# A change to a kernel

A Trainium2 kernel in Tile. Each change is traced through the code before it is run; then its result is given, and at the end why.

## The inputs

From the reference program:

~~~python
D_MODEL = 2048
BATCH = 1
SEQ = 512
DEPTH = 1
D_MIX = D_MODEL
D_RNN = D_MIX // 2
RNN_BLOCKS = 16
RNN_BLOCK = D_RNN // RNN_BLOCKS
CONV_WIDTH = 4
LRU_C = 8.0
MLA_HEADS = 8
QK_NOPE = 128
QK_ROPE = 64
V_HEAD = 128
D_ATT = MLA_HEADS * V_HEAD
Q_LORA = 512
KV_LORA = 512
ROPE_THETA = 10000.0
Q_BLOCK = 128
EPS = 1e-6
IN_SPLITS = (D_RNN, D_RNN, Q_LORA, KV_LORA, QK_ROPE, D_ATT)
D_IN = D_RNN + D_RNN + Q_LORA + KV_LORA + QK_ROPE + D_ATT
ADA_SCALE = 0.5
PLE_DIM = 256
A_HEADS = 16
A_KV_GROUPS = 4
A_REP = A_HEADS // A_KV_GROUPS
HEAD_DIM = 64
A_WIDTH = A_HEADS * HEAD_DIM
A_KV_WIDTH = A_KV_GROUPS * HEAD_DIM
CMP_LEN = 32
CMP_STRIDE = 16
CMP_RATIO = CMP_LEN // CMP_STRIDE
SEL_BLOCK = 64
SEL_TOP_N = 16
WINDOW = 512
FORCE_BONUS = 1000.0
B_WIDTH = D_MODEL // 2
B_GROUPS = 8
B_GROUP_DIM = B_WIDTH // B_GROUPS
B_CHUNK = 128
N_BRANCHES = 2
NEG = -1e30
IN_WIDTH = int(sum(IN_SPLITS_2))
SPLIT_IDX = [int(c) for c in np.cumsum(IN_SPLITS_2)[:-1]]
def setup_inputs(seed=0):
    out = dict(first_inputs(seed))
    for name, value in second_inputs(seed + 1).items():
        if name != "x":
            out[name + "_2"] = value
    return out
def setup_inputs(seed=0):
    import zlib
    import numpy as np
    out = dict(_drawn_inputs(seed))
    spreads = {}
    factors = {'b_ada': 5.397,
     'conv_b': 8.0,
     'b_rg_a': 64.0,
     'b_rg_x': 58.193,
     'q_a_norm': 8.0,
     'w_uq': 3.67,
     'kv_a_norm': 8.0,
     'q_norm_nope': 8.0,
     'q_norm_rope': 8.0,
     'k_norm_nope': 8.0,
     'k_norm_rope': 8.0,
     'norm_g_2': 2.845,
     'cmp_pe_k_2': 8.0,
     'cmp_w1_k_2': 4.585,
     'cmp_w2_k_2': 4.825,
     'cmp_pe_v_2': 28.473,
     'ln_v_g_2': 8.0,
     'ln_v_b_2': 32.836,
     'sgu_b_2': 6.259}
    for name, (base, spread) in spreads.items():
        noise = np.random.default_rng([zlib.crc32(name.encode()), seed]).standard_normal(out[name].shape)
        drawn = base * np.exp(spread * noise) if base else spread * noise
        out[name] = __import__('jax').numpy.asarray(drawn.astype(out[name].dtype))
    for name, factor in factors.items():
        out[name] = (out[name] * factor).astype(out[name].dtype)
    return out
~~~

## The kernel

This version passes the check below. Parts that the changes do not touch are left out, as marked.

~~~python
from contextlib import ExitStack
import numpy as np
import concourse.bass as bass
import concourse.tile as tile
from concourse import mybir
F32 = mybir.dt.float32
F32R = mybir.dt.float32r
I32 = mybir.dt.int32
AF = mybir.ActivationFunctionType
OP = mybir.AluOpType
AX = mybir.AxisListType
S = 512
D = 2048
TB = S // 128
KT = D // 128
EPS = 1e-6
NSLOT = 78
NW = 10
LD = 4
LS = 3
ADALD0 = 16
ADALD = 4
POOL = (1, 4, 7, 10, 13)
POOL0 = (1, 3, 6, 9)
# ... lines 25 to 32 stand in the diff
NEG = -1e30
FILL = (2, 3, 3, 3, 5)
WIDTH = 2
BACKLOG = 4.0
SLACK = 0.0
def consts():
    p = np.arange(128)
    c = np.zeros((128, 672), np.float32)
    c[:, 0:128] = np.eye(128)
    c[:, 128:256] = np.where(p[:, None] >= p[None, :], 0.0, NEG)
    c[:, 256:384] = p[:, None] >= p[None, :]
    t = np.arange(TB)[None, :, None] * 128 + p[:, None, None]
    end = np.arange(32) * 16 + 31
    ok = (t >= end[None, None, :]) & (np.arange(32) < 31)
    c[:, 384:512] = np.where(ok, 0.0, NEG).reshape(128, 128)
    c[:, 512:640] = ok.reshape(128, 128)
    c[:, 640:672] = (1.0 / (np.float32(10000.0) ** (np.arange(0, 64, 2, dtype=np.float32) / np.float32(64.0))))[None]
# ... lines 50 to 63 left out
ROWS = (("b_ada", 48), ("conv_w", 32), ("conv_b", 8), ("b_rg_a", 8), ("b_rg_x", 8), ("lam", 8), ("qa", 4), ("kva", 4),
# ... lines 65 to 70 left out
def layout(inputs):
# ... lines 72 to 75 left out
    rows = np.concatenate([a.pop(names[n]).reshape(c, 128) for n, c in ROWS])
    a["cols"] = rows.T
    a["xT"] = a.pop("x")[0].T
    a["pT"] = a.pop("p_2")[0, 0].T
    a["pos"] = a.pop("positions")[0].reshape(TB, 128).T
    a.update(consts())
    return {k: np.ascontiguousarray(v) for k, v in a.items()}
class Clock:
    def __init__(self):
        self.t = dict(PE=0.0, V=0.0, A=0.0, G=0.0, Q=0.0, pipe=0.0)
# ... lines 86 to 109 left out
class Sides:
# ... lines 111 to 113 left out
    def enqueue(self, g):
        self.queue.append(g)
# ... lines 116 to 127 left out
    def admit(self):
        wide = sum(1 for e in self.active if e[1])
        while self.queue and wide < self.width:
            self.spawn(self.queue.pop(0), True)
            wide += 1
    def pump(self):
        self.admit()
        t = self.clock.t
        for e in list(self.active):
            if max(t["V"], t["A"]) > t["PE"] + BACKLOG:
                return
            for n in range(STEPS):
                if n and not e[3]:
                    break
                if e not in self.active or max(t["V"], t["A"]) > t["PE"] + BACKLOG:
# ... lines 143 to 146 left out
    def until(self, done):
        while not done():
            self.advance(min(self.active, key=self.late))
    def drain(self):
        self.admit()
        while self.active:
            self.advance(min(self.active, key=self.late))
class Unit:
    def __init__(self, loads, shape, mm, pre=None, hold=1, half=False):
        self.loads, self.shape, self.mm, self.pre, self.hold, self.half = loads, shape, mm, pre, hold, half
        self.raw = self.hi = self.lo = None
def emit(ctx, tc, I, out, dbg=None, stop=None):
    nc = tc.nc
    V, A, T, G, Q = nc.vector, nc.scalar, nc.tensor, nc.gpsimd, nc.sync
    cp = ctx.enter_context(tc.tile_pool(name="cp", bufs=1))
# ... lines 162 to 167 left out
    def slot(shape, name, dt=F32):
        return sp.tile(shape, dt, name=name, tag="s", padded_shape=None)
    def wslot(shape, name, dt=F32):
        return wp.tile(shape, dt, name=name, tag="w")
    def bank(name="ps", shape=(128, 512)):
        return pp.tile(list(shape), F32, name=name, tag="p")
    def small(name, n=16):
        return mp.tile([128, n], F32, name=name, tag="m")
# ... lines 176 to 180 left out
    def f(ap):
        return ap.bitcast(F32)
# ... lines 183 to 188 left out
    def tt(o, a, b, op):
        V.tensor_tensor(o, a, b, op=op)
        clock.note("V", 0.07 + size(o) * 1.04e-3, [o], [a, b])
# ... lines 192 to 194 left out
    def ts(o, a, s1, s2, op0, op1=None):
        if op1 is None:
            V.tensor_scalar(o, a, s1, None, op0=op0)
        else:
            V.tensor_scalar(o, a, s1, s2, op0=op0, op1=op1)
        clock.note("V", 0.07 + per_lane(s1, s2) + size(o) * (1.04e-3 if psum(a) else 0.52e-3), [o], [a, s1, s2])
    def vcopy(o, a):
        V.tensor_copy(o, a)
        clock.note("V", 0.07 + size(o) * (1.04e-3 if psum(a) else 0.52e-3), [o], [a])
    def stt(o, a, s, b, op0, op1, **k):
        V.scalar_tensor_tensor(o, a, s, b, op0=op0, op1=op1, **k)
        clock.note("V", 0.07 + per_lane(s) + size(o) * 1.04e-3, [o, *k.values()], [a, s, b])
    def reduce(o, a, op, **k):
        V.tensor_reduce(o, a, AX.X, op, **k)
        clock.note("V", 0.07 + size(a) * 1.04e-3, [o], [a])
    def recip(o, a):
        V.reciprocal(o, a)
        clock.note("V", 0.07 + size(o) * 8e-3, [o], [a])
    def act(o, a, fn=AF.Identity, **k):
        A.activation(o, a, fn, **k)
        n = sum(isinstance(x, bass.AP) for x in k.values())
        clock.note("A", (0.05 if psum(a) else 0.095) + 0.093 * n + size(a) * 0.835e-3,
                   [o] + ([k["accum_out"]] if "accum_out" in k else []), [a, *k.values()])
    def mm(o, l, r, start, stop_):
        T.matmul(o, l, r, start=start, stop=stop_)
        clock.note("PE", max(0.107, size(r) * (0.419e-3 if r.dtype == F32R else 1.67e-3)), [o], [l, r])
    def tr(o, a, i):
        T.transpose(o, a, i)
        clock.note("PE", 0.112, [o], [a])
# ... lines 224 to 226 left out
    def split(src, hi, lo, scale=None):
        if scale is None:
            act(hi, src, AF.Copy)
            tt(lo, src, f(hi), OP.subtract)
        else:
            act(hi, src, AF.Identity, scale=scale)
            stt(lo, src, scale, f(hi), OP.mult, OP.subtract)
    def mm3(o, lh, ll, rh, rl, start=False, stop_=False):
        mm(o, lh, rh, start, False)
        mm(o, lh, rl, False, False)
        mm(o, ll, rh, False, stop_)
    def rsqrt(x, n, name="rs"):
        g = rsqrt_steps(x, n, name)
        while True:
# ... lines 241 to 244 left out
    def rsqrt_steps(x, n, name):
        y, t = small(name + "y"), small(name + "t")
# ... lines 247 to 258 left out
    cst = cp.tile([128, 672], F32, name="cst")
    dma("Q", cst, I["cst"])
    ident = cst[:, 0:128]
    tril = cst[:, 256:384]
    cmask = cst[:, 128:256]
    cmadd = cst[:, 384:512]
    cm01 = cst[:, 512:640]
    inv = cst[:, 640:672]
    praw = [slot([128, 512], f"praw{k}") for k in range(2)]
    for k in range(2):
        dma("Q", praw[k], I["pT"][k * 128:(k + 1) * 128, :])
    ccol = cp.tile([128, 16], F32, name="ccol")
    dma("A", ccol, I["c"][0].rearrange("(p k) -> p k", k=16))
    cols = cp.tile([128, NCOL], F32, name="cols")
    dma("A", cols, I["cols"])
    def col(name, i=0):
        r = WHERE[name]
# ... lines 276 to 281 stand in the diff
    ts(ccol, ccol, 0.5, None, OP.mult)
    modT = cp.tile([128, 48], F32, name="modT")
    sides = Sides(clock, WIDTH)
    spine = []
    ALL = slice(None)
    def wrows(w, k0, k1, c0, c1):
        return [((ALL, ALL), w[k0 * 128:k1 * 128, c0:c1].rearrange("(k p) n -> p k n", p=128))]
    pTh, pTl = [], []
    ple_d = [[dram(f"ple{b}_{c}") for c in range(4)] for b in range(TB)]
    def ple_prep():
        for k in range(2):
            h, l = slot([128, 512], f"pTh{k}", F32R), slot([128, 512], f"pTl{k}", F32R)
            split(praw[k], h, l)
            pTh.append(h)
            pTl.append(l)
    def ple_unit(c):
        def mmf(hi, lo):
            for b in range(TB):
                ps = bank("pple")
                t = slice(b * 128, (b + 1) * 128)
# ... lines 302 to 304 left out
                act(o, ps, AF.Copy)
# ... lines 306 to 316 left out
    def row_rsqrt(ssum, name, keep_cols=None):
        ps = bank("pn" + name)
        for b in range(TB):
            mm(ps[:, b:b + 1], ssum[:, b * 128:(b + 1) * 128], ones[:, 0:1], True, True)
        yield [ps]
        ms = small("ms" + name)
# ... lines 323 to 325 left out
        if keep_cols is not None:
            vcopy(keep_cols, r)
        yield [r]
        dg = slot([128, TB, 128], "dg")
        for b in range(TB):
            ts(dg[:, b, :], ident, r[:, b:b + 1], None, OP.mult)
        yield [dg]
        pr = bank("pR")
        for b in range(TB):
            mm(pr[:, b * 128:(b + 1) * 128], ones, dg[:, b, :], True, True)
        R = slot([128, 512], "R" + name)
        yield [pr]
        act(R, pr, AF.Copy)
# ... lines 339 to 360 left out
    def ada_dma(upto):
        while ada_next[0] < min(upto, KT * 8):
# ... lines 363 to 367 left out
    def ada_sum(accs, n):
        ps = bank("pada")
        for j in range(n):
            for i, a in enumerate(accs):
                mm(ps[:, j:j + 1], a[:, j * 128:(j + 1) * 128], ones[:, 0:1], i == 0, i == len(accs) - 1)
        return ps
    def ada_group(g):
        accs = [slot([128, 512], "aacc") for _ in range(2)]
        a3 = [a.rearrange("p (s n) -> p s n", s=2) for a in accs]
        for k in range(16):
            w = ada_raw.pop((g, k))
# ... lines 379 to 382 left out
            yield EAGER, [w]
            if k == 0:
                ts(a3[0], w, ccol[:, 0:1], None, OP.mult)
            elif k == 1:
                act(a3[1], w, AF.Identity, scale=ccol[:, 1:2])
            elif j:
                act(w, w, AF.Identity, scale=ccol[:, k:k + 1])
# ... lines 390 to 394 left out
        if g == 0:
            while "x" not in R_:
# ... lines 397 to 399 left out
        ps = ada_sum(accs, 4)
# ... lines 401 to 404 left out
        for k in (k0, k0 + 1):
            act(xT[k], xT[k], AF.Identity, scale=modT[:, 16 + k:17 + k], bias=modT[:, k:k + 1])
            hh[k] = slot([128, 512], f"hh{k}", F32R)
            hl[k] = slot([128, 512], f"hl{k}", F32R)
            act(hh[k], xT[k], AF.Copy)
            tt(hl[k], xT[k], f(hh[k]), OP.subtract)
# ... lines 411 to 416 left out
    def ada_until(g):
        while ada["done"] < g:
            x, e = ada["x"], ada["gen"]
            if x in sides.active and (ada["stuck"] or sides.late(x) <= max(sides.late(e), clock.t["V"]) + 0.3):
# ... lines 421 to 423 left out
    def ada_gate():
        ws = {}
        nxt = [0]
        def load(upto):
            while nxt[0] < min(upto, 64):
# ... lines 429 to 440 left out
        for c in range(4):
            accs = [slot([128, 512], "agacc") for _ in range(2)]
            for k in range(16):
                i = 16 * c + k
                w = ws.pop(i)
# ... lines 446 to 448 left out
                elif k == 1:
                    act(accs[1], w, AF.Identity, scale=ccol[:, 1:2])
                elif k % 2:
                    act(w, w, AF.Identity, scale=ccol[:, k:k + 1])
# ... lines 453 to 469 left out
    def early_unit(g, js=(0, 1)):
        def mmf(hi, lo):
            for n, j in enumerate(js):
                for jj in (2 * j, 2 * j + 1):
                    if g == 0:
                        early[jj] = bank("pearly")
                    for k in (2 * g, 2 * g + 1):
                        s = slice((2 * n + jj % 2) * 128, (2 * n + jj % 2 + 1) * 128)
                        mm3(early[jj], hi[:, k - 2 * g, s], lo[:, k - 2 * g, s], hh[k], hl[k], k == 0, k == KT - 1)
                        yield
                    if g == 7:
                        a = slot([128, 512], "early")
                        act(a, early[jj], AF.Copy)
# ... lines 483 to 486 left out
        loads = [((ALL, slice(n * 256, (n + 1) * 256)),
# ... lines 488 to 490 left out
    def part_unit(g, k0, k1, m0, c0, n, pre=None):
        def mmf(hi, lo):
            for j in range(n):
                ps = bank("pp1")
                for k in range(k0, k1):
                    s = slice(j * 128, (j + 1) * 128)
# ... lines 497 to 499 left out
                if g == 0:
                    acc1[m] = slot([128, 512], f"acc{m}")
                    act(acc1[m], ps, AF.Copy)
# ... lines 503 to 519 left out
    rgc = cp.tile([128, 48], F32, name="rgc")
    def rg_prep():
        for nm, w in (("a", I["w_rg_a"][0]), ("x", I["w_rg_x"][0])):
            for half in range(2):
                t = slot([128, 4, 128], f"bd{nm}{half}")
                V.memset(t, 0.0)
                for s in range(2):
                    src = w[half * 8:(half + 1) * 8].rearrange("(m s) i j -> s i m j", s=2)[s]
                    dma("G", t[s * 64:(s + 1) * 64, :, s * 64:(s + 1) * 64], src)
# ... lines 529 to 536 left out
        act(e, z, AF.Exp, scale=-1.0)
# ... lines 538 to 550 left out
    def rg(i, xr, gr):
        w = slot([128, 2, 2, 128], "bdw", F32R)
        for a, nm in enumerate("ax"):
            split(bd[nm, i // 4][:, i % 4, :], w[:, 0, a, :], w[:, 1, a, :])
# ... lines 555 to 563 left out
        act(xh, xc, AF.Copy)
        yield [xh]
        tt(xl, xc, f(xh), OP.subtract)
        yield [xl, w]
        pr, pi = bank("prg"), bank("pig")
# ... lines 569 to 572 left out
        act(la, pr, AF.Tanh, scale=0.5, bias=rgc[:, i:i + 1])
        act(ti, pi, AF.Tanh, scale=0.5, bias=rgc[:, 8 + i:9 + i])
# ... lines 575 to 579 left out
        act(e2, la, AF.Exp, scale=2.0)
        act(a, la, AF.Exp)
        yield
        act(la, la, AF.Tanh, scale=-1.0)
        tg = slot([128, 512], "tg")
        act(tg, gr, AF.Tanh, scale=0.5)
# ... lines 586 to 590 left out
        act(e2, e2, AF.Sqrt, scale=1.0 / 16)
        yield [e2]
        tt(ti, ti, e2, OP.mult)
        V.tensor_tensor_scan(la, a, ti, 0.0, op0=OP.mult, op1=OP.add)
        clock.note("V", 0.61, [la], [a, ti])
# ... lines 596 to 599 left out
        act(yrh[i], la, AF.Copy)
        yield [yrh[i]]
        tt(yrl[i], la, f(yrh[i]), OP.subtract)
# ... lines 603 to 605 left out
    def last_unit(m, c0, after, pre=None):
        def mmf(hi, lo):
            ps = bank("pp1")
# ... lines 609 to 611 left out
            a = acc1.pop(m)
# ... lines 613 to 616 left out
    def rg_start(i, xr, gr):
        sides.enqueue(rg(i, xr, gr))
# ... lines 619 to 623 left out
    def after_gr(i):
        def fn(a):
            rg_start(i, keep.pop(("xr", i)), a)
# ... lines 627 to 631 left out
    def silu2_gen(x):
        t = slot(list(x.shape), "tg")
        yield [x]
        act(t, x, AF.Tanh, scale=0.5)
# ... lines 636 to 650 left out
    def panel_units(w, c0, lh, ll, nk, n, kper, after, pre=None, whole=False):
# ... lines 652 to 654 left out
        def mk(u):
            def mmf(hi, lo):
                if u == 0:
                    st["ps"] = [bank("ppan") for _ in range(TB)]
                for b in range(TB):
                    t = slice(b * 128, (b + 1) * 128)
# ... lines 661 to 670 left out
    def whole_units(w, c0, lh, ll, nk, n, kper, after, pre):
        ws = {}
        nu = nk // kper
        def mk(u):
            def mmf(hi, lo):
# ... lines 676 to 678 left out
                for b in range(TB):
                    ps = bank("ppan")[:, :n]
# ... lines 681 to 692 left out
    def after_p(kind, o, n):
        def fn(b, ps):
# ... lines 695 to 697 left out
            if b % 2:
                act(store[b][:, o:o + n], ps[:, :n], AF.Copy)
            else:
                vcopy(store[b][:, o:o + n], ps[:, :n])
# ... lines 702 to 713 left out
    def rope_tables():
# ... lines 715 to 717 left out
        for j, nm in enumerate(("q_norm_rope", "k_norm_rope")):
            src = I[nm]
# ... lines 720 to 738 left out
        c2, s2 = co.rearrange("p b i -> p (b i)"), si.rearrange("p b i -> p (b i)")
# ... lines 740 to 766 left out
    def mla_prep(kind):
        src, g = (qc, "qa") if kind == "q" else (kvc, "kva")
        ss = small("mss")
        junk = slot([128, 512], "junk2")
        yield [src[b] for b in range(TB)]
# ... lines 772 to 803 left out
        ps = bank("pkr")
# ... lines 805 to 812 left out
    def attend(score, scale, gate, v, po, vd, first, last):
# ... lines 814 to 840 left out
        def norm(X, p, sm):
            for j, b, s in segs_(X, p):
                den = sm[:, 4 * j + 1:4 * j + 2]
# ... lines 844 to 848 left out
        XS = ((3,), (0, 2), (1,))
        ps = [sc(XS[0]), sc(XS[1]), None]
        sm = [small("sm") for _ in XS]
# ... lines 852 to 858 left out
        ps[2] = sc(XS[2])
# ... lines 860 to 873 left out
        def trans(J):
            pt_ = bank("pPT")
# ... lines 876 to 920 left out
    def after_kv(hp):
        def fn(b, ps):
# ... lines 923 to 929 left out
            for h in range(2):
                act(t["vh", h][:, b, :], p2[:, h, 128:256], AF.Copy)
            for h in range(2):
                vcopy(t["k", h][:, b, :], p2[:, h, 0:128])
                tt(t["vl", h][:, b, :], p2[:, h, 128:256], f(t["vh", h][:, b, :]), OP.subtract)
# ... lines 935 to 954 left out
    def to_channels(t, key, g):
        ps = bank("pqT")
        for b in range(TB):
            tr(ps[:, b * 128:(b + 1) * 128], t[key][:, b, :], ident)
        h, l = slot([128, 512], "qTh", F32R), slot([128, 512], "qTl", F32R)
        yield [ps]
        act(h, ps, AF.Identity, scale=col(g))
        yield [h]
        stt(l, ps, col(g), f(h), OP.mult, OP.subtract)
        t["T", key] = (h, l)
    def mla_q(hp, t):
        ss = small("hss")
        yield from head_stats(t, (("q", 0), ("q", 1), "r"), ss)
        r = rsqrt(ss[:, :16], 16, "hr")
        for i in range(2):
            gtt(t["q", i], t["q", i], r[:, 4 * i:4 * i + 4, None].to_broadcast([128, TB, 128]), OP.mult)
        yield
        x3 = t["r"].rearrange("p b n d -> p (b n) d")
        tt(x3, x3, r[:, 8:16, None].to_broadcast([128, 8, 64]), OP.mult)
# ... lines 974 to 979 left out
        ps = bank("pqr")
        for b in range(TB):
            tr(ps[:, b * 128:(b + 1) * 128], qr[:, b].rearrange("p n d -> p (n d)"), ident)
        yield [ps]
        for h in range(2):
            s = slice(h * 64, (h + 1) * 64)
            qa = slot([128, 512], "qrA", F32R)
            act(qa[s], ps[s], AF.Copy)
            t["R", h] = [qa, None]
        yield [t["R", 1][0]]
        for h in range(2):
            s = slice(h * 64, (h + 1) * 64)
            o = slice((1 - h) * 64, (2 - h) * 64)
            qa = t["R", h][0]
            ql = t["R", h][1] = slot([64, 512], "qrl", F32R)
            tt(ql, ps[s], f(qa[s]), OP.subtract)
            vcopy(qa[o], f(qa[s]))
    def mla_k(hp, t):
        ss = small("hss")
        yield from head_stats(t, (("k", 0), ("k", 1)), ss)
        r = rsqrt(ss[:, :8], 8, "hr")
        for i in range(2):
            gtt(t["k", i], t["k", i], r[:, 4 * i:4 * i + 4, None].to_broadcast([128, TB, 128]), OP.mult)
# ... lines 1003 to 1005 left out
        while ("R", 1) not in t or t["R", 1][1] is None or "kr" not in kst:
            yield
        for h in range(2):
            sides.enqueue(mla_head(2 * hp + h, h, t))
    def mla_head(hd, h, t):
# ... lines 1011 to 1017 left out
        def score(o, b):
            n = 128 * (b + 1)
            q = slice(b * 128, (b + 1) * 128)
            mm(o, qh[:, q], kh[:, :n], True, False)
            mm(o, qh[:, q], kl[:, :n], False, False)
            mm(o, ql[:, q], kh[:, :n], False, False)
            mm(o, qa[:, q], ka[:, :n], False, False)
            mm(o, qrl[:, q], ka[0:64, :n], False, True)
        po = bank("pO")
        def v(po_, j, ph, pl, first, last):
            mm3(po_[:, j * 128:], t["vh", h][:, j, :], t["vl", h][:, j, :], ph, pl, first, last)
        yield from attend(score, 192.0 ** -0.5, None, v, po, 128, True, True)
        yield [po, gz]
        y = slot([128, 512], "yatt")
        stt(y, po, 0.5, gz, OP.mult, OP.mult)
# ... lines 1033 to 1035 left out
        act(yah[hd], y, AF.Copy)
        yield [yah[hd]]
        tt(yal[hd], y, f(yah[hd]), OP.subtract)
# ... lines 1039 to 1047 left out
    def out_r(m):
# ... lines 1049 to 1053 left out
        def mmf(hi, lo):
            ps = bank("po1")
# ... lines 1056 to 1058 left out
            x = blk.pop(m)
# ... lines 1060 to 1068 left out
    def out_a(m):
# ... lines 1070 to 1076 left out
        def mmf(hi, lo):
            ps = bank("po1")
# ... lines 1079 to 1081 left out
            x1 = blk.pop(("p", m))
# ... lines 1083 to 1085 left out
            split(x1, h2h[m], h2l[m], cols[:, WHERE["normg"] + m:WHERE["normg"] + m + 1])
# ... lines 1087 to 1102 left out
    rs2 = cp.tile([128, TB], F32, name="rs2")
# ... lines 1104 to 1115 left out
    def bcast(src, n, off=0):
        return bass.AP(tensor=src.tensor, offset=src.offset + off, ap=[[0, 128], [1, n]])
    def ch_units(w, c0, n, after, pre=None, kt=KT, rhs=None):
        st = {}
        rh, rl = rhs or (h2h, h2l)
        def mk(u):
            def mmf(hi, lo):
                if u == 0:
                    st["ps"] = bank("pch")
# ... lines 1125 to 1134 left out
    def normed(ps, name, n=128, scale=None):
        x = slot([n, 512], name)
        if scale is None:
            tt(x, ps, R_["2"][:n], OP.mult)
        else:
            stt(x, ps, scale, R_["2"][:n], OP.mult, OP.mult)
# ... lines 1141 to 1148 left out
    def gelu2_gen(x, **k):
# ... lines 1150 to 1156 left out
        act(q, q, AF.Tanh, scale=c1)
        yield [q]
        stt(x, q, 1.0, x, OP.add, OP.mult, **k)
    def after_v(c):
        def fn(b, ps):
            if c == 0 and b == 0:
                vx["sum"] = small("lnsum")
                vx["left"] = 2 * TB
            x = vx[b, c] = slot([128, 512], "vx")
            act(x, ps, AF.Identity, scale=rs2[:, b:b + 1])
            sides.spawn(v_gelu(b, c))
        return fn
    def v_gelu(b, c):
        sm = vx["sum"]
        yield from gelu2_gen(vx[b, c], accum_out=sm[:, 2 * b + c:2 * b + c + 1])
# ... lines 1172 to 1174 left out
    def sgu_load():
        for half in range(2):
            w = vx["w", half] = slot([128, 4, 128], "sguw")
            dma("G", w, I["sgu_w_2"][0, half * 4:(half + 1) * 4].rearrange("g t s -> t g s"))
            for nm, src in (("g", "ln_v_g_2"), ("b", "ln_v_b_2")):
                t = vx[nm, half] = slot([128, 512], "ln")
                dma("G", t, bcast(I[src], 512, half * 512))
            t = vx["s", half] = slot([128, 4, 128], "sgub")
            dma("G", t, bcast(I["sgu_b_2"], 512, half * 512).rearrange("p (g t) -> p g t", g=4))
    def sgu():
        sm = vx["sum"]
        mu = small("lnmu")
        tt(mu[:, 0:4], sm[:, 0:8:2], sm[:, 1:8:2], OP.add)
        ts(mu[:, 0:4], mu[:, 0:4], -1.0 / 1024, None, OP.mult)
        yield
        for b in range(TB):
# ... lines 1191 to 1193 left out
            for c in range(2):
                q = slot([128, 512], "gq")
                act(q, vx[b, c], AF.Square, accum_out=sm[:, 8 + 2 * b + c:9 + 2 * b + c])
        yield [sm]
        va = small("lnva")
        tt(va[:, 0:4], sm[:, 8:16:2], sm[:, 9:16:2], OP.add)
# ... lines 1200 to 1202 left out
        for b in range(TB):
            for c in range(2):
                yield
                x = vx.pop((b, c))
# ... lines 1207 to 1210 left out
                act(vh[b, c], x, AF.Copy)
                yield [vh[b, c]]
                tt(vl[b, c], x, f(vh[b, c]), OP.subtract)
        for half in range(2):
            w = vx["w", half]
            tt(w, w, tril[:, None, :].to_broadcast([128, 4, 128]), OP.mult)
            yield [w]
            ps = bank("pwT")
            for g in range(4):
                tr(ps[:, g * 128:(g + 1) * 128], w[:, g, :], ident)
            wh, wl = slot([128, 4, 128], "wTh", F32R), slot([128, 4, 128], "wTl", F32R)
            p3 = ps.rearrange("p (g t) -> p g t", g=4)
            yield [ps]
            act(wh, p3, AF.Copy)
            yield [wh]
            tt(wl, p3, f(wh), OP.subtract)
            for g in range(4):
                yield [wl, vl[TB - 1, half]]
                ps = bank("psv")
                s = slice(g * 128, (g + 1) * 128)
# ... lines 1231 to 1235 left out
                tt(o, ps.rearrange("p (b t) -> p b t", b=TB),
                   vx["s", half][:, g:g + 1, :].to_broadcast([128, TB, 128]), OP.add)
# ... lines 1238 to 1243 left out
    rsc = cp.tile([128, 16], F32, name="rsc")
    gates = cp.tile([128, TB, 48], F32, name="gates")
    nk_ = {}
    kB = [[None, None], [None, None]]
    cmp_t = {}
    kc_ = {}
    def nsa_prep():
        P6 = slice(64, 70)
        rowt = nk_["rowt"] = slot([128, 512], "rowt")
        dma("G", rowt[P6], I["rws"][:, 0:512])
        dma("G", rsc[P6], I["rws"][:, 1152:1168])
# ... lines 1255 to 1259 left out
        for gi in range(2):
            for br in range(2):
                kB[gi][br] = slot([128, 512], "kB", F32R)
                act(kB[gi][br][P6], k[P6], AF.Copy)
        cmp_t["kB"] = cp.tile([128, 128], F32R, name="kcB")
        act(cmp_t["kB"][P6], c[P6], AF.Copy)
# ... lines 1266 to 1271 left out
    def compress(kind):
        while "sgu" not in done:
# ... lines 1274 to 1286 left out
        for g in range(4):
            e = slot([128, 264], "E")
            V.memset(e[:, 256:264], 0.0)
            src = kc_[kind, g // 2][(g % 2) * 64:(g % 2 + 1) * 64]
            sv = src.rearrange("p (m q) -> p q m", q=2)
            yield [src]
            for q in range(2):
                if q:
                    act(e[q * 64:(q + 1) * 64, 0:256], sv[:, q, :], AF.Copy)
                else:
                    vcopy(e[q * 64:(q + 1) * 64, 0:256], sv[:, q, :])
            E.append(e)
        yield w1r
        for q in range(4):
            w = slot([128, 4, 128], "w1s", F32R)
            src = w1r[q // 2][:, (q % 2) * 4:(q % 2) * 4 + 4, :]
            act(w[:, :, 0:64], src, AF.Copy)
            yield [w]
            tt(w[:, :, 64:128], src, f(w[:, :, 0:64]), OP.subtract)
            w1.append(w)
        w2h, w2l = slot([64, 64], "w2h", F32R), slot([64, 64], "w2l", F32R)
        act(w2h, w2r, AF.Copy)
        yield [w2h]
        tt(w2l, w2r, f(w2h), OP.subtract)
        hid = bank("phid")
        for c in range(4):
            a = slot([128, 4, 128], "cA")
            o, r0 = c // 2, (c % 2) * 4
            for g in range(4):
                ev = E[g].rearrange("p (n r) -> p r n", r=8)
                tt(a[:, :, g * 32:(g + 1) * 32], ev[:, r0:r0 + 4, o:o + 32],
                   pec[:, 4 * c:4 * c + 4, None].to_broadcast([128, 4, 32]), OP.add)
            ah, al = slot([128, 4, 128], "cAh", F32R), slot([128, 4, 128], "cAl", F32R)
            yield [a]
            act(ah, a, AF.Copy)
            yield [ah]
            tt(al, a, f(ah), OP.subtract)
            yield [al]
            for l in range(4):
                mm(hid[:, :128], w1[c][:, l, :], ah[:, l, :], c == 0 and l == 0, False)
                mm(hid[:, :128], w1[c][:, l, :], al[:, l, :], False, c == 3 and l == 3)
        yield [hid]
        hs, th = slot([64, 128], "hs"), slot([64, 128], "th")
        act(th, hid[64:128, :128], AF.Copy)
# ... lines 1331 to 1333 left out
        act(th, hs, AF.Tanh, scale=0.5)
        yield [th]
        stt(hs, th, 1.0, hs, OP.add, OP.mult)
        hh_, hl_ = slot([64, 128], "hTh", F32R), slot([64, 128], "hTl", F32R)
        yield [hs]
        split(hs, hh_, hl_, 0.5)
        yield [hl_]
        po = bank("pcmp")
        if kind == "k":
            mm3(po[:64, :128], w2h, w2l, hh_, hl_, True, True)
            ka = cp.tile([128, 128], F32R, name="kcA")
            yield [po]
            act(ka[0:64], po[:64, :128], AF.Copy)
            yield [ka]
            tt(ka[64:128], po[:64, :128], f(ka[0:64]), OP.subtract)
            vcopy(cmp_t["kB"][0:64], f(ka[0:64]))
            cmp_t["kA"] = ka
        else:
# ... lines 1352 to 1361 stand in the diff
        sides.spawn(gl_gen(x))
    def gl_gen(x):
        yield [x]
        ps = bank("pgl")
        for b in range(TB):
            tr(ps[:, b * 48:(b + 1) * 48], x[:, b * 128:(b + 1) * 128], ident[:48, :48])
        g2 = gates.rearrange("p b c -> p (b c)")
        yield [ps]
        act(g2, ps[:, :192], AF.Tanh, scale=0.5)
        yield [g2]
        ts(g2, g2, 0.5, 0.5, OP.mult, OP.add)
    for kind, c0 in (("k", 1024), ("v", 1280)):
        for t in range(2):
            spine += ch_units(w2, c0 + t * 128, 128, after_c(kind, t),
                              (lambda: sides.spawn(nsa_prep())) if kind == "k" and t == 0 else None)
    spine += ch_units(w2, 2560, 48, after_gl)
    kA, vS, qT, zA, oT = {}, {}, {}, {}, {}
    def after_k(gp, br):
        def fn(ps):
            sides.spawn(k_gen(gp, br, normed(ps, "kT")))
        return fn
    def k_gen(gp, br, x):
        yield [x]
        aa = []
        for gi in range(2):
            s = slice(gi * 64, gi * 64 + 64)
            a = slot([128, 512], "kA", F32R)
            act(a[s], x[s], AF.Copy)
            aa.append(a)
        yield aa
        for gi in range(2):
            s, o = slice(gi * 64, gi * 64 + 64), slice((1 - gi) * 64, (1 - gi) * 64 + 64)
# ... lines 1394 to 1399 stand in the diff
    def after_vv(gp, br):
        def fn(ps):
            sides.spawn(v_gen(gp, br, normed(ps, "vT")))
        return fn
    def v_gen(gp, br, x):
        yield [x]
        ps = bank("pvT")
        for b in range(TB):
            tr(ps[:, b * 128:(b + 1) * 128], x[:, b * 128:(b + 1) * 128], ident)
        vv = [slot([128, TB, 128], "vS", F32R) for _ in range(2)]
        p3 = ps.rearrange("p (b d) -> p b d", b=TB)
        yield [ps]
        for gi in range(2):
            act(vv[gi][:, :, 0:64], p3[:, :, gi * 64:gi * 64 + 64], AF.Copy)
        yield vv
        for gi in range(2):
            tt(vv[gi][:, :, 64:128], p3[:, :, gi * 64:gi * 64 + 64], f(vv[gi][:, :, 0:64]), OP.subtract)
        vS[gp, br] = vv
    def after_qq(t):
        def fn(ps):
            qT[t] = normed(ps, "qT", scale=0.125)
        return fn
    def after_za(t):
        def fn(ps):
            zA[t] = normed(ps, "za")
            sides.spawn(silu2_gen(zA[t]))
        return fn
    def start_heads(gp):
        def fn():
            if gp:
                sides.drain()
# ... lines 1431 to 1487 stand in the diff
            def score(out_, b):
                n = 128 * (b + 1)
                qs = slice(b * 128, (b + 1) * 128)
                mm(out_, qA[:, qs], a[:, :n], True, False)
                mm(out_, qB[:70, qs], bb[:70, :n], False, True)
            def v(po_, j, p_h, p_l, first, last):
                mm(po_[:, j * 128:], vv[:, j, :], p_h, first, False)
                mm(po_[:, j * 128:], vv[:, j, :], p_l, False, last)
            yield from attend(score, 1.0, lambda b: gates[:, b, (br + 1) * 16 + h:(br + 1) * 16 + h + 1], v, po, 64,
                              False, br == 1)
        yield [po]
        if t not in oT:
            oT[t] = slot([128, 512], "oT")
        x = oT[t]
        low = slot([64, 512], "low")
        act(low, po[64:128], AF.Copy)
        yield [low]
        tt(x[s], po[:64], low, OP.add)
        if ("half", t) in oT:
            show(f"nsa{t}", x)
            z = zA.pop(t)
# ... lines 1509 to 1514 left out
    def gp_units(gp):
        us = []
        for br, (ck, cv) in enumerate(((1536, 1792), (2048, 2304))):
            us += ch_units(w2, ck + gp * 128, 128, after_k(gp, br))
            us += ch_units(w2, cv + gp * 128, 128, after_vv(gp, br))
        for t in range(4 * gp, 4 * gp + 4):
            us += ch_units(w2, t * 128, 128, after_qq(t))
        for t in range(4 * gp, 4 * gp + 4):
# ... lines 1523 to 1537 left out
    def ob_gen(i, x):
        yield from silu2_gen(x)
        u = uzt.pop(i)
        sv = uzt.pop(("sv", i))
# ... lines 1542 to 1551 left out
    def mg_gen(m, x):
        yield [x]
        act(x, x, AF.Tanh, scale=0.5)
# ... lines 1555 to 1568 left out
    def load_up():
# ... lines 1570 to 1575 left out
        while len(done["ob"]) < 8:
# ... lines 1577 to 1579 left out
        for n, (_, oh, ol, i) in enumerate(lst):
            while n + 3 < 16 and n + 3 >= 8 and lst[n + 3][3] not in done["oa"]:
                yield
            x = raw.pop(n)
            h, l = slot([128, 512], "oh", F32R), slot([128, 512], "ol", F32R)
            yield [x]
            act(h, x, AF.Copy)
            yield [h]
            tt(l, x, f(h), OP.subtract)
# ... lines 1589 to 1608 left out
    def after_up(j, m):
        def fn(ps):
            t = sg[j, m]
            stt(t, t, 1.0, ps, OP.add, OP.mult)
            if j == 0:
                tt(t, t, sg.pop((1, m)), OP.add)
                mgh[m], mgl[m] = slot([128, 512], f"mgh{m}", F32R), slot([128, 512], f"mgl{m}", F32R)
                split(sg.pop((0, m)), mgh[m], mgl[m], 0.5)
# ... lines 1617 to 1633 left out
    def after_o2(m):
        def fn(ps):
            x = xl.pop(m)
# ... lines 1637 to 1639 left out
            split(x, x2h[m], x2l[m])
            sides.spawn(x2_gen(m, x))
        return fn
    def x2_gen(m, x):
        yield [x]
        ps = bank("px2")
        for b in range(TB):
            tr(ps[:, b * 128:(b + 1) * 128], x[:, b * 128:(b + 1) * 128], ident)
        o = slot([128, TB, 128], "x2o")
        yield [ps]
        act(o, ps.rearrange("p (b n) -> p b n", b=TB), AF.Copy)
# ... lines 1651 to 1653 left out
    ssq = cp.tile([128, TB, 8], F32, name="ssq")
# ... lines 1655 to 1680 left out
    def after_gate(i):
        def fn(b, ps):
            c0, n = panels[i]
            t = slot([128, n], "tgate")
            act(t, ps[:, :n], AF.Tanh, scale=0.5)
# ... lines 1686 to 1698 left out
    def part_gen(b):
        yield [ssq]
        p = part[b] = small("part")
        reduce(p[:, 0:1], ssq[:, b, :last], OP.add)
        ts(p[:, 0:1], p[:, 0:1], 1.0 / D, EPS, OP.mult, OP.add)
    def finish(b, x, fg):
# ... lines 1705 to 1710 left out
        for c in range(4):
            y = x3[b, c] if c < 3 else x3[b, c][:, :panels[last][0] - 1536]
            if c < 2:
                act(y, y, AF.Identity, scale=r)
# ... lines 1715 to 1729 left out
    issued = {"dma": 0, "split": 0, "live": 0, "i": 0}
    def space(u):
        return slot if u.half else wslot
    def fetch(upto):
        while issued["dma"] < len(spine):
# ... lines 1735 to 1738 left out
            for (k, n), src in u.loads:
                dma("Q", u.raw[:, k, n], src)
            issued["dma"] += 1
            issued["live"] += not u.half
    def split_next():
        u = spine[issued["split"]]
        u.hi, u.lo = space(u)([128, *u.shape], "whi", F32R), space(u)([128, *u.shape], "wlo", F32R)
        split(u.raw, u.hi, u.lo)
        u.raw = None
        issued["split"] += 1
        issued["live"] += not u.half
    def ahead(force, more=True):
        i = issued["i"]
        while force and issued["split"] <= i and issued["split"] < len(spine):
            fetch(issued["split"] + 1)
# ... lines 1754 to 1757 left out
        while issued["split"] < issued["dma"]:
            u = spine[issued["split"]]
            t = clock.t
            if (issued["split"] >= i + LS + (8 if u.half else 0) or not u.half and issued["live"] >= NW or
                    clock.known(u.raw) > t["PE"] + AHEAD or max(t["V"], t["A"]) > t["PE"] + LATE):
                break
            split_next()
    def begin():
# ... lines 1766 to 1775 left out
        while "sums" not in ada:
# ... lines 1777 to 1780 left out
    for i, u in enumerate(spine):
# ... lines 1782 to 1785 left out
        for _ in u.mm(u.hi, u.lo):
# ... lines 1787 to 1797 left out
def build(nc, arrays, dbg=None, stop=None):
    I = {}
    for name, a in arrays.items():
        I[name] = nc.dram_tensor(f"in_{name}_dram", a.shape, mybir.dt.from_np(a.dtype), kind="ExternalInput").ap()
# ... lines 1802 to 1815 left out
~~~

## The check

Each version is built for the chip and then run in the instruction-level simulator with its race detector on. The run must end, and the outputs must be finite and agree with the reference within bounds. A version can fail by a data race, a semaphore race, a deadlock, NaN or inf, wrong values, a read of memory that it has not written, or a refusal by the build. The simulator fills memory that was never written with NaN and refuses most reads of bytes that still belong to an earlier tile. Tile gives a tile its slot at its first write; tiles of one tag take their slots in the order in which the code first writes them, while other ready work may be reordered; a deadlock over slots is found when the kernel is built.

## Change 1, to the kernel above

~~~diff
--- before.py
+++ after.py
@@ -25,8 +25,8 @@
 ORDER = (0, 1, 2, 10, 3, 11, 4, 12, 5, 13, 6, 14, 7, 15)
 DMAT = -100
 AHEAD = 0.0
-EAGER = 0.0
-STEPS = 3
+EAGER = 0.01
+STEPS = 2
 UPB = 3
 UPM = 26
 LATE = 5.0
@@ -276,6 +276,8 @@
         return cols[:, r + i:r + i + 1]
     ones = cp.tile([128, 128], F32, name="ones")
     V.memset(ones, 1.0)
+    zero = cp.tile([128, 1, 1], F32, name="zero")
+    V.memset(zero, 0.0)
     tmpc = small("tmpc")
     act(tmpc[:, :16], ccol, AF.Tanh, scale=0.5)
     stt(ccol, tmpc[:, :16], 1.0, ccol, OP.add, OP.mult)
@@ -1352,10 +1354,13 @@
             for g in range(4):
                 mm3(po[:32, g * 64:(g + 1) * 64], hh_[:, g * 32:(g + 1) * 32], hl_[:, g * 32:(g + 1) * 32], w2h, w2l,
                     True, True)
-            vc = cp.tile([32, 4, 128], F32R, name="vc")
+            vc = cp.tile([128, 4, 128], F32R, name="vc")
             yield [po]
             p3 = po[:32, :256].rearrange("p (g d) -> p g d", g=4)
-            split(p3, vc[:, :, 0:64], vc[:, :, 64:128])
+            split(p3, vc[0:32, :, 0:64], vc[0:32, :, 64:128])
+            yield [vc]
+            for r in range(1, 4):
+                act(vc[r * 32:(r + 1) * 32], f(vc[0:32]), AF.Copy)
             cmp_t["v"] = vc
     def after_gl(ps):
         x = normed(ps, "gl", 48)
@@ -1394,6 +1399,10 @@
             tt(aa[gi][o], x[s], f(aa[gi][s]), OP.subtract)
             kA[2 * gp + gi, br] = aa[gi]
     def put_kB(gp):
+        for n, rows, src in (("zA", 128, cmp_t["kA"]), ("zB", 70, cmp_t["kB"])):
+            z = cmp_t[n, gp] = slot([128, 2, 224], n, F32R)
+            act(z[:rows], zero[:rows].to_broadcast([rows, 2, 224]), AF.Copy)
+            vcopy(z[:rows, :, 96:128], f(src[:rows, gp * 64:gp * 64 + 64]).rearrange("p (g n) -> p g n", g=2))
         for gi in range(2):
             for br in range(2):
                 vcopy(kB[gi][br][0:64], f(kA[2 * gp + gi, br][gi * 64:gi * 64 + 64]))
@@ -1431,57 +1440,89 @@
             while len(vS) < 2 * gp + 2 or len(kA) < 4 * gp + 4 or "v" not in cmp_t or "kA" not in cmp_t:
                 sides.advance(min(sides.active, key=sides.late))
             put_kB(gp)
-            for h in range(8):
-                sides.enqueue(nsa_head(8 * gp + h))
-        return fn
-    def nsa_head(h):
-        g = h // 4
+            heads = {h: nsa_head(h) for h in range(8 * gp, 8 * gp + 8)}
+            groups_ = {g: nsa_group(g) for g in (2 * gp, 2 * gp + 1)}
+            a, b = groups_
+            for x in (groups_[a], heads[4 * a], heads[4 * a + 1], groups_[b], *(heads[h] for h in range(4 * a + 2, 4 * a + 8))):
+                sides.enqueue(x)
+        return fn
+    qs_, pc_ = {}, {}
+    def nsa_group(g):
         gp, gi = g // 2, g % 2
-        t, od = h // 2, h % 2
-        s, o = slice(od * 64, od * 64 + 64), slice((1 - od) * 64, (1 - od) * 64 + 64)
-        q = qT[t]
-        qA, qB = slot([128, 512], "qA", F32R), slot([128, 512], "qB", F32R)
-        yield [q]
-        act(qA[s], q[s], AF.Copy)
-        act(qB[64:70], nk_["rowt"][64:70], AF.Identity, scale=rsc[64:70, h:h + 1])
-        yield [qA]
-        vcopy(qA[o], f(qA[s]))
-        tt(qB[0:64], q[s], f(qA[s]), OP.subtract)
-        yield [qA, qB, kB[gi][0], kB[gi][1]]
-        po = bank("pO")
+        for h in range(4 * g, 4 * g + 4):
+            t, od = h // 2, h % 2
+            s, o = slice(od * 64, od * 64 + 64), slice((1 - od) * 64, (1 - od) * 64 + 64)
+            q = qT[t]
+            qA, qB = slot([128, 512], "qA", F32R), slot([128, 512], "qB", F32R)
+            yield [q]
+            act(qA[s], q[s], AF.Copy)
+            act(qB[64:70], nk_["rowt"][64:70], AF.Identity, scale=rsc[64:70, h:h + 1])
+            yield [qA]
+            vcopy(qA[o], f(qA[s]))
+            tt(qB[0:64], q[s], f(qA[s]), OP.subtract)
+            qs_[h] = (qA, qB)
+        yield [qB]
         ps = bank("pcs")
+        for r in range(4):
+            qA, qB = qs_[4 * g + r]
+            cs = slice(96 - 32 * r, 224 - 32 * r)
+            mm(ps, cmp_t["zA", gp][:, gi, cs], qA, r == 0, False)
+            mm(ps, cmp_t["zB", gp][:70, gi, cs], qB[:70], False, r == 3)
+        sT = slot([128, 512], "sT")
+        yield [ps]
+        act(sT, ps, AF.Copy)
+        yield [sT]
+        ps = bank("pcS")
         for b in range(TB):
-            qs, ks = slice(b * 128, (b + 1) * 128), slice(g * 32, (g + 1) * 32)
-            mm(ps[:, b * 32:(b + 1) * 32], qA[:, qs], cmp_t["kA"][:, ks], True, False)
-            mm(ps[:, b * 32:(b + 1) * 32], qB[:70, qs], cmp_t["kB"][:70, ks], False, True)
+            tr(ps[:, b * 128:(b + 1) * 128], sT[:, b * 128:(b + 1) * 128], ident)
+        c = slot([128, 4 * TB, 32], "cs")
+        c2 = c.rearrange("p n k -> p (n k)")
+        c4 = c.rearrange("p (b r) k -> p b r k", r=4)
+        def over(m):
+            return m.rearrange("p (b k) -> p b k", b=TB)[:, :, None, :].to_broadcast([128, TB, 4, 32])
+        def each(m):
+            return m[:, :, None].to_broadcast([128, 4 * TB, 32])
+        mx, den = small("cmx")[:, 0:16], small("cden")[:, 0:16]
         yield [ps]
-        c = slot([128, TB, 32], "cs")
-        c2 = c.rearrange("p b n -> p (b n)")
-        sm = small("csm")
-        mx, den = sm[:, 0:4], sm[:, 4:8]
-        tt(c2, ps[:, :128], cmadd, OP.add)
+        tt(c4, ps.rearrange("p (b r k) -> p b r k", b=TB, r=4), over(cmadd), OP.add)
         reduce(mx, c, OP.max)
-        tt(c, c, mx[:, :, None].to_broadcast([128, TB, 32]), OP.subtract)
+        yield [mx]
+        tt(c, c, each(mx), OP.subtract)
         yield [c]
         act(c2, c2, AF.Exp)
         yield [c]
         reduce(den, c, OP.add)
         recip(den, den)
-        tt(den, den, gates[:, :, h], OP.mult)
-        tt(c2, c2, cm01, OP.mult)
-        tt(c, c, den[:, :, None].to_broadcast([128, TB, 32]), OP.mult)
+        d3 = den.rearrange("p (b r) -> p b r", r=4)
+        tt(d3, d3, gates[:, :, 4 * g:4 * g + 4], OP.mult)
+        yield [den]
+        tt(c4, c4, over(cm01), OP.mult)
+        yield [c]
+        tt(c, c, each(den), OP.mult)
         yield [c]
         pt_ = bank("pcT")
         for b in range(TB):
-            tr(pt_[:32, b * 128:(b + 1) * 128], c[:, b, :], ident)
-        ph, pl = slot([32, 512], "cPh", F32R), slot([32, 512], "cPl", F32R)
+            tr(pt_[:, b * 128:(b + 1) * 128], c2[:, b * 128:(b + 1) * 128], ident)
+        ph, pl = slot([128, 512], "cPh", F32R), slot([128, 512], "cPl", F32R)
         yield [pt_]
-        act(ph, pt_[:32], AF.Copy)
+        act(ph, pt_, AF.Copy)
         yield [ph]
-        tt(pl, pt_[:32], f(ph), OP.subtract)
-        yield [pl]
-        mm(po, cmp_t["v"][:, g, :], ph, True, False)
-        mm(po, cmp_t["v"][:, g, :], pl, False, False)
+        tt(pl, pt_, f(ph), OP.subtract)
+        pc_[g] = (ph, pl)
+    def nsa_head(h):
+        g = h // 4
+        gp, gi = g // 2, g % 2
+        t, od = h // 2, h % 2
+        s = slice(od * 64, od * 64 + 64)
+        while g not in pc_:
+            yield
+        qA, qB = qs_.pop(h)
+        ph, pl = pc_[g]
+        yield [pl, kB[gi][0], kB[gi][1]]
+        po = bank("pO")
+        r = slice(h % 4 * 32, h % 4 * 32 + 32)
+        mm(po, cmp_t["v"][r, g, :], ph[r], True, False)
+        mm(po, cmp_t["v"][r, g, :], pl[r], False, False)
         for br in range(2):
             a, bb = kA[g, br], kB[gi][br]
             vv = vS[gp, br][gi]
~~~

### Trace

1. The hunks, in order.
- `EAGER` 0.0→0.01, `STEPS` 3→2: emission order of the side generators.
- New `zero` [128,1,1] fp32 in `cp`, memset on VectorE.
- `vc` grows to 128 partitions; split into rows 0:32, three ScalarE copies to rows 32:128.
- `put_kB`: two new tag "s" slots `zA`, `zB` [128,2,224] F32R per `gp`, zero fill, then columns 96:128.
- `start_heads`: queues two `nsa_group` generators among eight heads.
- `nsa_group(g)`: qA/qB for four heads, banks `pcs`, `pcS`, `pcT`, slots `sT`, `cs`, `cPh`, `cPl`, smalls `cmx`, `cden`.
- `nsa_head`: pops `qs_[h]`, two K=32 matmuls at partitions `h % 4 * 32` into `po`, then the unchanged `attend`.

2. `vc`. `split` writes rows 0:32, columns 0:64 and 64:128, so all of `vc[0:32]` exists before `act(vc[r * 32:(r + 1) * 32], f(vc[0:32]), AF.Copy)` fills 32:64, 64:96, 96:128. Starts are quadrant aligned. The values copied are already F32R-rounded, so the copy keeps them. `cmp_t["v"]` is set after the copies. Space: the allocator reserves a tile's bytes on all 128 partitions, so `vc` stays 4×128×4 = 2048 bytes; `zero` adds one padded tile.

3. `zA`, `zB`. Size 2×224×4 = 1792 bytes, inside a 2048-byte slot. `act(z[:rows], zero...)` covers every column of rows 0:128 (zA) and 0:70 (zB); reads are `zA[:, gi, cs]` and `zB[:70, gi, cs]`, inside those rows. Source `kA` [128,128]: rows 0:64 and 64:128 written in `compress`. `kcB`: rows 64:70 from `nsa_prep`, rows 0:64 from `compress`, the latter before `cmp_t["kA"] = ka`, which `start_heads` waits on. Columns: gp=1, gi=1 gives 64+32 = 96..128, equal to the old `g*32` for g=3. Both producers write an F32R output. Written before read throughout.

4. Score stacking. `cs = slice(96 - 32 * r, 224 - 32 * r)`: r=0 is 96:224, keys at local columns 0:32; r=1 is 64:192, keys at 32:64; r=3 is 0:128, keys at 96:128. So head r lands on output partitions 32r:32r+32 and adds exact zeros elsewhere. Every matmul writes 128 partitions × 512 columns; `start` only at r=0 on the zA matmul, `stop` at r=3. One group, one bank. All start at partition 0, one row tile. `qA` rows `s` and `o` make 128; `qB` rows 0:64 and 64:70 make 70. The product is the old one, transposed.

5. Softmax layout. After `tr`, block b of `pcS` is [token, (r k)], so the bank is (b r k), matching `c4`. `cmadd` is `reshape(128,128)` of (p, b, k), and `over` broadcasts on r. `mx`, `den` hold 16 = (b r) columns of a 16-wide small. `gates[:, :, 4g:4g+4]` is [128,4,4], element (b, r) = old `gates[:, b, h]`. The `tt` has one PSUM input. For token 0, all entries are -1e30, minus max gives 0, den = 32, then `cm01` zeroes them: finite. `pcT` then holds [(r k), token], so `ph[r]` rows belong to head `h % 4`. Values agree with the old code.

6. Who writes `gates` first? `gl_gen`, spawned by `after_gl` on the spine before the `gp_units`; `sides.until`-style waiting in `start_heads` advances `min(sides.active, key=sides.late)` until `vS` and `kA`, spawned later, are complete. The first read now comes after about ten yields of the group, a distance like the old head's. Low risk, not closed by a printed line.

7. Emission order. Queue for gp=0: G0, H0, H1, G1, H2..H7, width 2. G0 and H0 start; H0 spins on `while g not in pc_: yield` until G0 ends. H1 enters, then G1 when H0 or H1 ends. H4 enters only after G1 was admitted, so no head spins on an unadmitted group. Whether `min(self.active, key=self.late)` keeps picking a spinning head depends on `advance` and `late`, left out; `mla_k` and `compress` spin the same way, which suggests a bare yield is deferred but does not prove it.

8. Slots. G holds 8 qA/qB plus `sT`, `cs`, `cPh`, `cPl`; with G1 beside unfinished heads of G0 the peak is up to about 14 q slots, 2 z slots and several more, against roughly 8 before: some 12 to 15 extra of NSLOT = 78. The other live slots at that point sit in lines left out, so the total cannot be formed. A shortage would be a build deadlock. PSUM: a group holds at most two banks at once (`pcs`→`sT`→`pcS`, then `pcT`), fewer than the old head with `pO`. Possible, unproven.

9. The new matmuls into `po`. `r = slice(h % 4 * 32, ...)`: h=0 gives partitions 0:32, h=1 32:64, h=2 64:96, h=3 96:128. The Trainium skill, TensorE: Matmul & The Clock Gate, allows tile positions at 0/32/64/96 taken from the operands' start partitions; lhsT and rhs start together, output starts at 0. Legal. Both matmuls of the pair share one row tile.

10. Their neighbours on TensorE in the same bank. The next writers of `po` are in `v`: `mm(po_[:, j * 128:], vv[:, j, :], p_h, first, False)` with K=128 from partition 0. For h=0 the pair started at row 0, as before the change. For h=1 the pair sits at row tile 32 and `v` at row 0: two row positions writing one bank, same quadrants, overlapping columns, with a read-modify-write accumulation. The Trainium skill, PSUM — Partial Sum Buffer, says different row tiles may not access one bank at the same time and software must synchronise them. Tile gives two TensorE instructions queue order only, which does not suffice across row tiles of one tiling mode. Does a printed line order them? `v` waits for `p_h`, made from the transposes of `attend`, which wait on the exponentials of scores issued by `score`. A semaphore on a score matmul implies completion of the `po` pair only if that score matmul is issued after the pair.

11. That order. The pair needs a free `pO` slot, `vc`, `ph`, `pl`; the scores need `qA`, `qB`, `kA`, `kB` and a bank. All of tag "p" are first written in code order: `po` by the first of the pair, then the score banks. The second of the pair, `mm(po, ..., pl[r], False, False)`, needs `pl`, which may lag behind; for the first heads after a group (h=1 aside, h=0 and h=4 have r=0) `pl` is long complete when h=1 is admitted after G0 ends, or one VectorE op away. It precedes the scores in priority. The skill states matmuls start and end in program order, so ScalarE or VectorE waiting on a score matmul, then a transpose, the split, and `v` waiting on that split, form a semaphore chain from the pair to `v`. The body of `attend` is left out, but `v` cannot have `p_h` without that chain. The suspicion closes through data dependence.

12. The stretch between: score matmuls at row 0 follow the pair directly but write another live tile, hence another bank. A reused bank is handed over through its PSUM reader's release. No conflict arises there.

13. Accumulation bits. First of the pair has `start=True`, M=128, 512 columns: whole bank cleared and written; later matmuls add. `low` and `po[:64]` sum hi and lo halves as before.

14. Weighing. No printed line gives a certain fault. Values, shapes and first writes agree. Remaining risks in order: slot pressure on tag "s" under the new constants (deadlock at build), then the row-tile hand-over into `po`. The riskiest new access is `mm(po, cmp_t["v"][r, g, :], pl[r], False, False)`, closed by `v` consuming `p_h`, `p_l` derived from later-issued score matmuls. The forecast is a pass.

Verdict before the run: it passes the check (chance of passing: 66 in 100).

### Result

The version passed the check.

## Why change 1 passed

A near version read memory that it had not written:

~~~text
RuntimeError: Attempt to read data for sbuf tensor kcB_8162 (id: 1294) accessed memory that's partially uninitialized
~~~

From that version to this one:

~~~diff
--- before.py
+++ after.py
@@ -1400,8 +1400,8 @@
             kA[2 * gp + gi, br] = aa[gi]
     def put_kB(gp):
-        for n, src in (("zA", cmp_t["kA"]), ("zB", cmp_t["kB"])):
+        for n, rows, src in (("zA", 128, cmp_t["kA"]), ("zB", 70, cmp_t["kB"])):
             z = cmp_t[n, gp] = slot([128, 2, 224], n, F32R)
-            act(z, zero.to_broadcast([128, 2, 224]), AF.Copy)
-            vcopy(z[:, :, 96:128], f(src[:, gp * 64:gp * 64 + 64]).rearrange("p (g n) -> p g n", g=2))
+            act(z[:rows], zero[:rows].to_broadcast([rows, 2, 224]), AF.Copy)
+            vcopy(z[:rows, :, 96:128], f(src[:rows, gp * 64:gp * 64 + 64]).rearrange("p (g n) -> p g n", g=2))
         for gi in range(2):
             for br in range(2):
~~~

The most exposed new read is the copy of the compressed keys into `zB` in `put_kB`. `kcB` is a [128, 128] tile of which only 70 partitions are ever written: `act(cmp_t["kB"][P6], c[P6], AF.Copy)` with `P6 = slice(64, 70)` fills 6 rows, and `vcopy(cmp_t["kB"][0:64], f(ka[0:64]))` fills 64. Rows 70:128, 58 partitions, have no writer in the printed code. The original kernel was protected by `cmp_t["kB"][:70, ks]` in its matmul.

The near version copied `f(src[:, gp * 64:gp * 64 + 64])` over all 128 partitions for both sources. For `kA` that is sound, since `ka[0:64]` and `ka[64:128]` are both written. For `kcB` it reads the 58 unwritten rows, and the message names that tensor: `kcB_8162`, "partially uninitialized". The message names no instruction, but of the three lines that differ only this `vcopy` reads `kcB`.

The passing version carries `("zB", 70, cmp_t["kB"])` and reads `src[:rows, ...]`; the consumer reads `cmp_t["zB", gp][:70, gi, cs]`, inside the rows filled. The rule comes from the check and its message: the operand of a copy such as this `vcopy` may cover only written bytes, even where the result goes unused. The diff leaves the matmul as it is, so the near version's also stops at row 70 and the unwritten rows would reach no output on a chip; not run.

The trace in hindsight. The code shows a miscount in step 6: 15 yields of `nsa_group` stand before `tt(d3, d3, gates[:, :, 4 * g:4 * g + 4], OP.mult)`, against 6 before the read of `gates` in the old head, so the distance is neither about ten nor like the old one.

Step 3 decided it: it listed the writers of `kcB` as rows 0:64 and 64:70, set them against the 70 rows used for `zB`, and found the reads inside. That is the bound the near version lacked.

Steps 6, 7, 8 and 11 rested on left-out lines or a guess. The pass settles, for this build and simulator run, the write of `gates` before its read (6), the spinning heads (7) and the slot count on tag "s" (8). The race detector raised nothing on `po` (10, 11); that ordering across row tiles on a chip is not run.

To carry over. When a change adds a copy out of a tile that was allocated with 128 partitions but consumed through a slice such as `[:70]`, list the rows its writers cover and check that the new read stops at the same row.
